# A change to a kernel

A Trainium2 kernel in raw Bass. Each change is traced through the code before it is run; then its result is given, and at the end why.

## The inputs

From the reference program:

~~~python
D_MODEL = 1024
BATCH = 1
SEQ = 256
DEPTH = 2
HG_HEADS = 4
HG_DK = 128
HG_DV = 128
HG_F = HG_HEADS * HG_DK
HG_V = HG_HEADS * HG_DV
HG_CHUNK = 64
SB_HEADS = 8
SB_DH = 64
SB_W = SB_HEADS * SB_DH
SB_BLOCK = 128
PEER_HEADS = 8
PEER_NKEYS = 128
PEER_N = PEER_NKEYS * PEER_NKEYS
PEER_DKEY = 128
PEER_TOPK = 16
PEER_TOK_BLOCK = 16
DN_ALPHA = (2.0 * DEPTH) ** 0.25
DN_BETA = (8.0 * DEPTH) ** -0.25
LN_EPS = 1e-5
RMS_EPS = 1e-6
IN_SIZES = (HG_F, HG_F, HG_V, HG_V, SB_W, SB_W, SB_W, D_MODEL, D_MODEL)
IN_WIDTH = sum(IN_SIZES)
IN_SPLITS = tuple(int(s) for s in np.cumsum(IN_SIZES)[:-1])
GRID_W = 64
CTX_LEN = 256
N_MIXERS = 2
N_HEADS = 16
N_KV_HEADS = 4
HEAD_DIM = D_MODEL // N_HEADS
GROUP = N_HEADS // N_KV_HEADS
Q_DIM = N_HEADS * HEAD_DIM
KV_DIM = N_KV_HEADS * HEAD_DIM
WINDOW = 128
BLOCK = 128
ROPE_THETA = 10000.0
ROPE_QUARTER = HEAD_DIM // 4
CONV_WIDTH = 3
D_FF = 2816
N_MOD = 9
NEG_INF = -1e30
HALF_STEP = 0.5
_drawn_inputs = setup_inputs
def setup_inputs(seed=0):
    out = dict(first_inputs(seed))
    for name, value in second_inputs(seed + 1).items():
        if name != "x":
            out[name + "_2"] = value
    return out
def setup_inputs(seed=0):
    import zlib
    import numpy as np
    out = dict(_drawn_inputs(seed))
    spreads = {}
    factors = {'b_ada': 4.563, 'lb_logits': 8.0, 'hg_norm_g': 32.316, 'attn_sink_2': 8.0}
    for name, (base, spread) in spreads.items():
        noise = np.random.default_rng([zlib.crc32(name.encode()), seed]).standard_normal(out[name].shape)
        drawn = base * np.exp(spread * noise) if base else spread * noise
        out[name] = jnp.asarray(drawn.astype(out[name].dtype))
    for name, factor in factors.items():
        out[name] = (out[name] * factor).astype(out[name].dtype)
    return out
~~~

## The kernel

This version passes the check below. Parts that the changes do not touch are left out, as marked.

~~~python
import math
from contextlib import ExitStack
import numpy as np
import concourse.bass as bass
from concourse import mybir
F32 = mybir.dt.float32
U32 = mybir.dt.uint32
F32R = mybir.dt.float32r
ALU = mybir.AluOpType
ACT = mybir.ActivationFunctionType
AX_X = mybir.AxisListType.X
P = 128
D = 1024
KC = D // P
SEQ = 256
TT = SEQ // P
# ... lines 17 to 22 left out
SB_DH = 64
PEER_HEADS = 8
TOPK = 16
# ... lines 26 to 28 left out
D_FF = 2816
FC = D_FF // P
# ... lines 31 to 34 left out
QUARTERS = 4
QUARTER = 1024
ADA_FIRST = 4
BESIDE_MIXERS = (12, 10)
MOD_BESIDE = 2
# ... lines 40 to 44 left out
V_BMOD = 0
V_LB, V_HGG = 0, 8
V_NG, V_CW = 16, 112
V_LNG, V_LNB = 80, 72
# ... lines 49 to 51 left out
        self.sem = sem
        self.base = 0
    def at(self, k):
        return self.base + k
# ... lines 56 to 61 left out
        self.count.base = self.n
    def wait(self):
        self.eng.wait_ge(self.count.sem, self.n)
    def link(self, ins):
        self.tick(ins)
        self.wait()
# ... lines 68 to 97 left out
        self.name, self.n, self.each, self.cols, self.last = name, n, chunks, cols, last
        self.source, self.split, self.first, self.index = source, split, first, index
# ... lines 100 to 112 left out
        self.order, self.landed_before, self.tiles = order, landed_before, 0
# ... lines 114 to 117 left out
        self.landed, self.hi_made, self.lo_made = landed, hi_made, lo_made
# ... lines 119 to 121 left out
        self.order = []
# ... lines 123 to 125 left out
    def add(self, name, n, chunks, cols, source, split=True, last=None, deep=False):
        first = len(self.order)
        index = sum(g.n for g in self.groups if g.split == split)
# ... lines 129 to 152 left out
    def group(self, after=0):
        at = self.now + after
        return self.groups[at] if 0 <= at < len(self.groups) else None
# ... lines 156 to 171 left out
        at = g.starts(t, 2 * half)
        cols = slice((c0 - at) * g.cols, (c1 - at) * g.cols)
# ... lines 174 to 178 left out
        slot, _ = g.place(t, j, turn)
# ... lines 180 to 222 left out
    def first_tile(self, g):
        return (g, 0) + g.place(0, 0, 0) if g is not None and g.split else None
# ... lines 225 to 228 left out
        before = self.groups[self.groups.index(g) - 1]
# ... lines 230 to 238 left out
    def split_lo(self, dve, tile, quarters=range(QUARTERS)):
        if tile is None:
            return
        g, t, slot, _ = tile
# ... lines 243 to 268 left out
        first, step = cols.start // 512, cols.step // 512
# ... lines 270 to 280 left out
        unit, at = 2 * t + c0 // 4, c0 % 4
# ... lines 282 to 287 left out
def _build(nc, ctx, a, out):
# ... lines 289 to 293 left out
    split_base = nc.sbuf_base
# ... lines 295 to 297 left out
    x_tok = sb("x_tok", [P, TT, D])
    z_tok = sb("z_tok", [P, TT, D])
    y_tok = sb("y_tok", [P, TT, D])
    hT_both = sb("hT", [P, 2, KC, SEQ], F32R)
    hT_hi, hT_lo = hT_both[:, 0], hT_both[:, 1]
    hT = (hT_hi, hT_lo)
    columns_in = sb("columns", [P, COLUMNS])
    vcol = columns_in[:, 0:4 * P].rearrange("p (g n) -> p g n", g=4)
    ident = columns_in[:, 4 * P:5 * P]
# ... lines 307 to 309 left out
    before = sb("before", [P, P])
# ... lines 311 to 316 left out
    scol = sb("scol", [P, KC])
# ... lines 318 to 325 left out
    ps = ctx.enter_context(nc.psum_tensor("ps", [P, 4, 1024], F32))
# ... lines 327 to 330 left out
    def begin_parts(name, size, dt=F32R, side_size=0):
# ... lines 332 to 334 left out
        if side_size:
            side = inner.enter_context(nc.sbuf_tensor(f"side_{name}", [P, side_size], F32))
        parts = None
        if size:
            parts = inner.enter_context(nc.sbuf_tensor(f"parts_{name}", [P, size], dt))
    def begin_stretch(name, arena_size, parts_size, side_size=0):
# ... lines 341 to 343 left out
        arena = outer.enter_context(nc.sbuf_tensor(f"arena_{name}", [P, arena_size], F32))
# ... lines 345 to 347 left out
        at, out_ = 0, []
# ... lines 349 to 362 left out
    lo_made = signal("quarters_split")
    unit_free = [signal(f"unit_free_{u}") for u in range(2)]
    vec_step = signal("vec_step")
# ... lines 366 to 379 left out
    cols_ready = signal("cols_ready")
    halves_landed = [ctx.enter_context(nc.semaphore(f"half_landed_{k}")) for k in range(2 * WeightStream.SLOTS)]
    GR = 8
# ... lines 383 to 414 left out
    hidden_turned = signal("hidden_turned")
# ... lines 416 to 433 left out
    x_added = signal("x_added")
    x_rooted = signal("x_rooted")
    x_normed = signal("x_normed")
    pair_turned = signal("pair_turned")
    pair_modulated = signal("pair_modulated")
    pair_split = signal("pair_split")
    lows_kept = signal("low_halves_kept")
    gates_added = signal("gate_halves_added")
# ... lines 442 to 449 left out
    weights = WeightStream(raw, w_hi, w_lo, w_whole, halves_landed, hi_made, lo_made, used, whole_used)
# ... lines 451 to 469 left out
        up = [w("w_up_a", l), w("w_up_b", l)]
# ... lines 471 to 474 left out
    def add_ffn(name, l, k, split=True):
# ... lines 476 to 480 left out
    def add_conv(name, split=True):
# ... lines 482 to 487 left out
        at = MOD_BESIDE * l
# ... lines 489 to 509 left out
        def _(sp):
            sp.dma_start(columns_in[:], a["columns"]).then_inc(columns_loaded.sem, 16)
            weights.first_loads(sp)
            sp.dma_start(x_tok[:], a["x"][0].rearrange("(t p) d -> p t d", p=P)) \
              .then_inc(tokens_loaded.sem, 16)
        @block.scalar
        def _(act):
            act.wait_ge(columns_loaded.sem, 16)
            act.wait_ge(vec_ready.sem, vec_ready.at(1))
            for k, at in enumerate((V_C, V_C2, V_CCTX)):
                ins = act.activation(cond[:, :, k], vcol[:, 0, at:at + 8], ACT.Silu)
            ins.then_inc(act_ready.sem, 1)
# ... lines 522 to 541 left out
        def _(act):
            s = Steps(act, act_step)
            s.link(act.activation(lbcol[:, 1, 0, :], lbcol[:, 1, 0, :], ACT.Sigmoid, scale=-1.0))
        @block.vector
        def _(dve):
            dve.wait_ge(act_step.sem, act_step.base)
            for l in range(DEPTH):
                dve.tensor_scalar(lbcol[:, l, 1, :], lbcol[:, l, 0, :], -1.0, 1.0,
                                  ALU.mult, ALU.add)
# ... lines 551 to 570 left out
    def blockwise(chunks, blocks):
        for b in range(blocks):
            for c in range(chunks):
                yield c, b
    def order(pe, start, n, blocks, chunk_arrives):
# ... lines 576 to 581 left out
    def project_features(pe, t, bank, x_parts, j=None, turn=None, arrive=None, chunk_arrives=None):
# ... lines 583 to 586 left out
        for start, n, parts in weights.sections(pe, t, j, turn):
            if arrive is not None:
                arrive(pe, start // 2)
            for c, b in order(pe, start, n, g.cols // P, chunk_arrives):
                row = start + c
                mm = product(pe, bank(b), [x[:, row, :] for x in x_parts],
# ... lines 593 to 605 stand in the diff
                pe.matmul(both.rearrange("p (k t) -> p k t", k=2), high[:, c, cols],
                          hT_both[:, :, row, :], start=row == 0, stop=False,
                          skip_group_check=True)
                mm = pe.matmul(both[:, 0:SEQ], low[:, c, cols], hT_hi[:, row, :],
                               start=False, stop=row == last, skip_group_check=True)
# ... lines 611 to 613 left out
    def project_down(pe, t, x_parts, unit):
        for start, n, parts in weights.sections(pe, t, t % 2, t // 2):
            for m in range(TT):
                for c in range(n):
                    group, row = divmod(8 * t + start + c, FC)
# ... lines 619 to 622 left out
    def project_by_token(pe, t, place, x_parts, first):
        g = weights.group()
        last = sum(g.each) - 1
        for m in range(TT):
            for start, n, parts in weights.sections(pe, t, t % 2, t // 2):
                for c in range(n):
                    row = start + c
# ... lines 630 to 635 left out
    def project_tokens(pe, t, place, x_parts, arrive=None, chunk_arrives=None):
        g = weights.group()
        last = sum(g.each) - 1
        for start, n, parts in weights.sections(pe, t, t % 2, t // 2):
            if arrive is not None:
                arrive(pe, start // 2)
            for c, m in order(pe, start, n, TT, chunk_arrives):
                row = start + c
                mm = product(pe, place(m),
                             [x[:, row, m * P:(m + 1) * P] for x in x_parts],
# ... lines 646 to 655 stand in the diff
    def second_tokens(pe, place, x_parts, chunk_arrives):
        for start, n, parts in weights.sections(pe, 0, 0, 0):
            for c in range(n):
                row = start + c
                chunk_arrives(pe, row)
# ... lines 661 to 663 left out
    def blocks_of(unit):
        return lambda b: ps[:, unit, b * SEQ:(b + 1) * SEQ]
    def tiles_of(unit, width=512):
        return lambda m: ps[:, unit, m * 512:m * 512 + width]
# ... lines 668 to 674 left out
    HI_EARLY, LO_EARLY = 3, 2
    def product_wait(eng, t):
        weights.wait_product(eng, t)
    def strip_products(pe, unit, start, part, chunks, columns=cond, opens=True):
# ... lines 679 to 687 left out
        dst, bias = adacol[:, l, :], vcol[:, 0, V_BADA + 48 * l:V_BADA + 48 * (l + 1)]
        row = arena[:, 0:1024].rearrange("k (u n) -> k u n", u=2)
# ... lines 690 to 729 left out
            def _(act):
                def tile(t, j, turn):
                    product_wait(act, t)
                    act.copy(row[:, j, :], ps[:, j, 0:512]).then_inc(mod_rows.sem, 1)
                with_last(n, act, tile)
                weights.split_hi(act, ahead, range(QUARTERS // 2))
# ... lines 736 to 783 left out
            def arrive(pe, chunk):
                pe.wait_ge(pair_split.sem, split_base + chunk // 2 + 1)
            return arrive
        return register
    PIECES = (slice(0, 1), slice(1, 2), slice(2, 4), slice(4, 6), slice(6, 8))
    def piece_of(chunk):
        return next(n for n, at in enumerate(PIECES) if chunk < at.stop)
    def keep_busy(pe, n, to=None):
        to = ps[:, 0, 0:256] if to is None else to
        for _ in range(n):
            pe.matmul(to, ident[:], level_mask[:, 0:2, :].rearrange("p g n -> p (g n)").bitcast(F32),
                      start=True, stop=True)
    def context_norm(scale, shift, gain, full, experts, heads):
        normed = y_tok
# ... lines 798 to 851 left out
        def _(sp):
            weights.feed(sp)
# ... lines 854 to 1017 left out
            def _(sp):
                beside.feed(sp)
# ... lines 1020 to 1182 left out
            def _(pe):
                unit_wait(pe, 1, 0)
                pe.wait_ge(outputs_kept.sem, outputs_kept.at(1))
                project_features(pe, 0, blocks_of(1), hT, arrive=between)
            @block.scalar
            def _(act):
                weights.split_hi(act, ahead)
                product_wait(act, 0)
                act.wait_ge(outputs_split.sem, outputs_split.at(HG_HEADS))
                keep_gate(act, 0)
            weights.turn_to(f"gates{l}")
            @block.sync
            def _(sp):
                weights.feed(sp)
# ... lines 1197 to 1204 left out
            def _(act):
                for t in range(3):
                    split_ahead(act=act, tile=(t, t % 2, t // 2))
                    product_wait(act, t)
                    keep_gate(act, t + 1)
            @block.vector
            def _(dve):
                for t in range(3):
                    split_ahead(dve=dve, tile=(t, t % 2, t // 2))
# ... lines 1214 to 1223 left out
        for t, c0, part in pieces:
# ... lines 1225 to 1253 left out
        def _(sp):
            load_rows(sp, l, 0)
            weights.feed(sp)
# ... lines 1257 to 1278 left out
            def split(pair):
                at = slice(2 * pair, 2 * pair + 2)
                dve.wait_ge(merged_rounded.sem, merged_rounded.at(pair + 1))
                dve.tensor_tensor(hT_lo[:, at, :], own[:, at, :], hT_hi[:, at, :].bitcast(F32),
                                  ALU.subtract).then_inc(merged_split.sem, 1)
# ... lines 1284 to 1302 left out
        split_base = merged_split.base
        for signal_ in (merged, merged_rounded, merged_split):
# ... lines 1305 to 1313 left out
        gain, offset = ln_cols(V_LNG, 1, l, 0), ln_cols(V_LNB, 2, l, 0)
        normed = y_tok
        @block.sync
        def _(sp):
            weights.feed(sp)
# ... lines 1319 to 1324 left out
            def turn(t, c):
                at = c % 4 * SEQ + t * P
                return pe.transpose(ps[:, 2 + c // 4, at:at + P],
                                    normed[:, t, c * P:(c + 1) * P], ident[:])
# ... lines 1329 to 1412 left out
        split_base = pair_split.base
# ... lines 1414 to 1420 left out
        for signal_ in (pair_turned, pair_modulated, pair_split):
            signal_.base += KC // 2
        weights.end()
        def arrive(pe, pair):
            pe.wait_ge(pair_split.sem, split_base + pair + 1)
        return arrive
    def ln_cols(at, group, l, k):
        first = at + (2 * l + k) * KC
# ... lines 1429 to 1604 left out
            def _(sp):
                weights.feed(sp)
            @block.gpsimd
            def _(gp):
                gp.wait_ge(index_made.sem, index_made.at(1))
                experts.fetch(gp, heads)
            @block.tensor
            def _(pe):
                mod_tensor(pe)
# ... lines 1614 to 1715 left out
    HEADS = 2 * TT * PEER_HEADS
# ... lines 1717 to 1739 left out
        def fetch(self, gp, heads, rows_ahead=0):
# ... lines 1741 to 1780 left out
        def use(self, dve, head, first, last, turn=0):
# ... lines 1782 to 1873 left out
    def fetching(block, experts, heads, rows_ahead=0):
        if experts is not None:
            @block.gpsimd
            def _(gp):
                experts.fetch(gp, heads, rows_ahead)
# ... lines 1879 to 1881 left out
    def close_layer(block, l, experts):
        last = l == DEPTH - 1
        first, heads = experts.done, HEADS - experts.done
# ... lines 1885 to 1887 left out
        normed = y_tok
# ... lines 1889 to 1904 left out
        def _(sp):
            load_rows(sp, l, 1)
# ... lines 1907 to 2125 left out
        split_base = pair_split.base
# ... lines 2127 to 2147 left out
        def arrive(pe, chunk):
            pe.wait_ge(pair_split.sem, split_base + piece_of(chunk) + 1)
        return arrive
    def gate_up(name, h, hff, silu, experts, heads):
        weights.begin(f"gu_{name}")
        with nc.Block(no_gpsimd_drain=True) as block:
            @block.sync
            def _(sp):
                weights.feed(sp)
            fetching(block, experts, heads)
            @block.tensor
            def _(pe):
                def tile(t, j, turn):
                    unit_wait(pe, j % 2, turn * 2 + j // 2)
                    project_features(pe, t, blocks_of(j % 2), h, j, turn)
                in_rounds(11, 4, pe, tile)
            @block.scalar
            def _(act):
                def tile(t, j, turn):
                    split_ahead(act=act, tile=(t, j, turn))
                    product_wait(act, t)
# ... lines 2169 to 2173 left out
            def _(dve):
                def tile(t, j, turn):
# ... lines 2176 to 2179 left out
                    dve.tensor_tensor(hff[0][:, bass.ds(t * 512, 512)], silu[:, j, :],
                                      ps[:, j, 512:1024], ALU.mult).then_inc(unit_free[j].sem, 1)
                with_last(11, dve, tile)
        experts.end_phase(heads)
# ... lines 2184 to 2192 stand in the diff
        @block.sync
        def _(sp):
            weights.feed(sp)
        @block.tensor
# ... lines 2197 to 2213 stand in the diff
                        mm = pe.transpose(first_hidden[:, c * SEQ + m * P:c * SEQ + (m + 1) * P],
                                          prod_tokens[:, m, c * P:(c + 1) * P], ident[:])
                mm.then_inc(hidden_turned.sem, 1)
            in_pairs(11, pe, tile, 1)
        @block.scalar
        def _(act):
# ... lines 2220 to 2231 stand in the diff
        def _(dve):
            v = Steps(dve, vec_step)
            start = v.n
            def add_halves(out_, j, first):
                blocks = slice(first, first + 2)
                return dve.tensor_tensor(out_.rearrange("p (b t) -> p b t", t=SEQ),
                                         quads_of(j)[:, blocks, 0, :],
# ... lines 2239 to 2251 stand in the diff
                    dve.tensor_tensor(hff[1][:, 0:512], first_hidden, hff[0][:, 0:512].bitcast(F32),
                                      ALU.subtract).then_inc(hidden_made.sem, 1)
# ... lines 2254 to 2276 stand in the diff
    def gate_columns(dve, gate, gain, weight):
        dve.scalar_tensor_tensor(out=bcol[:], in0=gate, scalar=weight, in1=gain,
                                 op0=ALU.mult, op1=ALU.mult).then_inc(gate_columns_made.sem, 1)
    def gate_row(pe):
        pe.wait_ge(gate_columns_made.sem, gate_columns_made.at(1))
# ... lines 2282 to 2376 stand in the diff
    def root_of_sums(act):
        act.wait_ge(y_summed.sem, y_summed.at(1))
        act.activation(stat[:, 2:4], stat[:, 0:2], ACT.Sqrt, bias=eps[:], scale=1.0 / D) \
           .then_inc(y_rooted.sem, 1)
    def sums_done():
        y_summed.base += 1
        y_rooted.base += 1
        x_added.base += TT
    def sum_squares(dve, parts_y):
        sums = stat[:, 32:40].rearrange("p (t g) -> p t g", g=4)[:, :, 0:parts_y]
        dve.wait_ge(y_squared.sem, y_squared.at(0))
        dve.tensor_reduce(stat[:, 0:2], sums, AX_X, ALU.add).then_inc(y_summed.sem, 1)
    def add_scaled(dve, v):
        dve.wait_ge(y_rooted.sem, y_rooted.at(1))
        v.link(dve.reciprocal(stat[:, 4:6], stat[:, 2:4]))
        for t in range(TT):
            dve.scalar_tensor_tensor(out=x_tok[:, t, :], in0=y_tok[:, t, :],
                                     scalar=stat[:, 4 + t:5 + t], in1=x_tok[:, t, :],
                                     op0=ALU.mult, op1=ALU.add).then_inc(x_added.sem, 1)
    def keep_gated(dve, u, g, width):
        cols = slice(g * width, (g + 1) * width)
# ... lines 2398 to 2411 left out
    def down(name, hff, experts, heads, row, helped=False):
# ... lines 2413 to 2418 left out
            def _(sp):
                weights.feed(sp)
            fetching(block, experts, heads)
            @block.tensor
            def _(pe):
                gate_row(pe)
                for u in range(2):
                    unit_wait(pe, u, 0)
                for t in range(DOWN_TILES):
                    project_down(pe, t, parts, 0)
# ... lines 2429 to 2469 left out
        def _(sp):
            weights.feed(sp)
        @block.tensor
        def _(pe):
            unit_wait(pe, 1, 0)
            for t in range(DOWN_TILES):
                if t < 3:
                    pe.wait_ge(hidden_made.sem, made + min(11, 4 * t + 4))
                project_down(pe, t, parts, 2)
# ... lines 2479 to 2503 left out
            def _(sp):
                weights.feed(sp)
            fetching(block, experts, heads, LATER)
            @block.tensor
            def _(pe):
                gate_row(pe)
                for t in range(2):
                    unit_wait(pe, t, 0)
                    project_tokens(pe, t, tiles_of(t), h)
# ... lines 2513 to 2532 left out
    def token_out(block, name, h, ready=None):
        weights.begin(name)
        @block.sync
        def _(sp):
            weights.feed(sp)
        @block.tensor
        def _(pe):
            for t in range(2):
                project_tokens(pe, t, tiles_of(2 + t), h, arrive=None if t else ready)
        @block.scalar
        def _(act):
            load_root_table(act)
            for t in range(2):
                split_ahead(act=act, tile=(t, t, 0), quarters=range(HI_EARLY if t else QUARTERS))
                product_wait(act, t)
                keep_squares(act, 2 + t, t, 512)
        @block.vector
        def _(dve):
            for t in range(2):
                split_ahead(dve=dve, tile=(t, t, 0), quarters=range(LO_EARLY if t else QUARTERS))
                product_wait(dve, t)
                keep_gated(dve, 2 + t, t, 512)
# ... lines 2555 to 2557 left out
    def context_add(parts_y, experts, heads, taken=0, helped=False):
# ... lines 2559 to 2570 left out
                def _(pe):
                    experts.shared_rows(pe, experts.helped, 0, 1, True)
# ... lines 2573 to 2592 left out
    def finish(block, parts_y):
        @block.scalar
        def _(act):
            root_of_sums(act)
        @block.vector
        def _(dve):
            sum_squares(dve, parts_y)
            add_scaled(dve, Steps(dve, vec_step))
        @block.sync
        def _(sp):
            for t in range(TT):
                sp.wait_ge(x_added.sem, x_added.at(t + 1))
                sp.dma_start(out[0, t * P:(t + 1) * P, :], x_tok[:, t, :]) \
                  .then_inc(stored.sem, 16)
            sp.wait_ge(stored.sem, 16 * TT)
# ... lines 2608 to 2611 left out
        at = V_NG + (l * 6 + k) * KC
        return vcol[:, 3, at:at + KC]
    def context_norm_in(l, k, gain, full, experts, heads):
        context_norm(mod_cols(l, k + 1, 1), lambda c: modcol[:, l, k * KC + c, 1:2],
                     gain_cols(l, gain), full, experts, heads)
    def enter(parts_y, l, k, gain, weight):
        (full,) = carve((KC, SEQ))
        return token_norm(parts_y, mod_cols(l, k + 1, 0), lambda c: modcol[:, l, k * KC + c, 0:1],
                          gain_cols(l, gain), full,
# ... lines 2621 to 2633 stand in the diff
        h, hff = carve((KC, SEQ), (D_FF * TT,), of=parts)
        silu = rows[:, 0, :].rearrange("p (u n) -> p u n", u=2)
        context_norm_in(l, k, gain, h, experts, heads[0])
        gate_up(name, (h,), (hff,), silu, experts, heads[1])
        down(name, (hff,), experts, heads[2], (mod_cols(l, k + 2, 1), gain_cols(l, gain + 1), 0.5),
# ... lines 2639 to 2643 left out
        at = V_CW + k * KC + c
        return vcol[:, 3, at:at + 1]
    def conv_projection(h, b_gate, u, up, experts, heads):
        weights.begin("conv_z")
        with nc.Block(no_gpsimd_drain=True) as block:
            @block.sync
            def _(sp):
                weights.feed(sp)
            fetching(block, experts, heads)
            @block.tensor
            def _(pe):
                for t in range(6):
                    unit_wait(pe, t % 2, t // 2)
                    project_features(pe, t, blocks_of(t % 2), h)
            @block.scalar
            def _(act):
                for t in range(4):
                    product_wait(act, t)
                    dst = b_gate[:, 4 * t:4 * t + 4, :] if t < 2 else u[:, 4 * (t - 2):4 * (t - 1), :]
                    act.copy(dst, ps[:, t % 2, :].rearrange("p (b t) -> p b t", t=SEQ)) \
                       .then_inc(unit_free[t % 2].sem, 1)
# ... lines 2665 to 2682 left out
    def conv_taps(b_gate, up, h, experts, heads):
# ... lines 2684 to 2686 left out
        with nc.Block(no_gpsimd_drain=True) as block:
            fetching(block, experts, heads)
            @block.scalar
            def _(act):
                for c in range(KC):
                    for k in range(3):
                        ins = act.activation(diagonals[:, 3 * c + k, :], ident[:], ACT.Copy,
                                             scale=conv_tap(k, c))
                    ins.then_inc(taps_spread.sem, 1)
# ... lines 2696 to 2720 left out
    def token_conv(block, b_gate, u, up, y, yT, entry):
        weights.begin("conv_x")
        pieces = (slice(0, 4), slice(4, 6), slice(6, 8))
        FIRST = 4
# ... lines 2725 to 2738 stand in the diff
                if n == 1:
                    act.wait_ge(conv_gated.sem, conv_gated.at(1))
                else:
                    act.wait_ge(unit_free[n // 2].sem, unit_free[n // 2].at(4))
                for c in range(pieces[n].start, pieces[n].stop):
                    ins = act.activation(y[:, c, :], up[:, c, 0:SEQ], ACT.Copy, scale=conv_tap(0, c))
                ins.then_inc(conv_tapped.sem, 1)
            def round_(n):
                act.wait_ge(conv_mixed.sem, conv_mixed.at(n + 1))
                act.activation(yT[0][:, pieces[n], :], y[:, pieces[n], :], ACT.Copy) \
# ... lines 2749 to 2754 stand in the diff
                             ps[:, t % 2, :].rearrange("p (b t) -> p b t", t=SEQ)) \
                       .then_inc(unit_free[t % 2].sem, 1)
# ... lines 2757 to 2765 left out
        def _(dve):
# ... lines 2767 to 2783 left out
            def split(n):
                at = pieces[n]
                dve.wait_ge(conv_rounded.sem, conv_rounded.at(n + 1))
                dve.tensor_tensor(yT[1][:, at, :], y[:, at, :], yT[0][:, at, :].bitcast(F32),
                                  ALU.subtract).then_inc(conv_split.sem, 1 if n else 2)
            v.tick(dve.memset(up[:, :, 0:1], 0.0))
# ... lines 2790 to 2800 stand in the diff
            gate_in(0, 4).then_inc(unit_free[0].sem, 1)
            split_ahead(dve=dve, tile=(4, 0, 2), quarters=(3,))
# ... lines 2803 to 2806 left out
            product_wait(dve, 5)
            gate_in(1, 5).then_inc(conv_gated.sem, 1)
            gate_in(2, 5).then_inc(unit_free[1].sem, 1)
            mix(1)
            split_ahead(dve=dve, tile=(5, 1, 2), quarters=(3,))
            split(1)
# ... lines 2813 to 2818 stand in the diff
            signal_.base += len(pieces)
        conv_split.base += FIRST
        weights.end()
        def ready(pe, pair):
            pe.wait_ge(conv_split.sem, split_base + pair + 1)
        return ready
    def conv(block, before):
        begin_stretch("conv_x", 8208, 2 * KC * SEQ)
        b_gate, u, up, y = carve((KC, SEQ), (KC, SEQ), (KC, SEQ + 2), (KC, SEQ))
# ... lines 2828 to 2831 left out
    def context_conv(experts):
        h, b_gate, up = carve((KC, SEQ), (KC, SEQ), (KC, SEQ + 2), of=parts)
# ... lines 2834 to 2856 left out
            def _(sp):
                weights.feed(sp)
# ... lines 2859 to 2870 left out
            def _(act):
                for t in range(2):
                    split_ahead(act=act, tile=(t, t, 0))
# ... lines 2874 to 2899 left out
    def queries_and_keys(block, qk, rot, vx, qkT, cos, sin, tmp, band, sink, entry):
        GROUP = 2 * NKV
        weights.begin("qkv")
        def scale_queries(act, first, unit):
            for t in range(TT):
                ins = act.activation(qk[:, t, first:first + 8, :],
                                     ps[:, unit, t * 512:(t + 1) * 512].rearrange("p (h d) -> p h d", d=HD),
                                     ACT.Copy, scale=HD ** -0.5)
            ins.then_inc(queries_scaled.sem, 1)
# ... lines 2909 to 2920 left out
        def _(sp):
            sp.dma_start(cos, a["k_cos"]).then_inc(loaded.sem, 16)
            sp.dma_start(sin, a["k_sin"]).then_inc(loaded.sem, 16)
# ... lines 2924 to 2930 stand in the diff
                if part == 3:
# ... lines 2932 to 2938 stand in the diff
            turn_heads(pe, NQ)
            project_tokens(pe, 2, tiles_of(3), hT, arrive=first_queries)
            pe.wait_ge(heads_copied.sem, heads_copied.at(2))
        @block.scalar
        def _(act):
            split_ahead(act=act, tile=(0, 0, 0))
            product_wait(act, 0)
# ... lines 2946 to 2955 left out
            product_wait(act, 1)
# ... lines 2957 to 2960 left out
            product_wait(act, 2)
# ... lines 2962 to 2981 left out
        for signal_ in (heads_rotated, heads_turned, heads_copied):
# ... lines 2983 to 2988 left out
        first_tile = weights.first_tile(weights.group())
# ... lines 2990 to 3137 left out
        for signal_ in (scored, peaked, expd, sink_expd, summed):
            signal_.base += STAGES
        queries_scaled.base += 1
        for signal_ in (heads_rotated, heads_turned, heads_copied):
# ... lines 3142 to 3173 left out
        _, gates = carve((4096,), (2 * KC, SEQ))
        o = y_tok[:, 0, :].rearrange("p (t n) -> p t n", t=TT)
        weights.turn_to(f"beside{l}")
        Y, L, S = [ap[:, 0:2 * StickBreaking.WIDTH].rearrange("p (n w) -> p n w", n=2)
                   for ap in (sg.rearrange("p h t -> p (h t)"), y_tok[:, 0, :], y_tok[:, 1, :])]
# ... lines 3179 to 3181 left out
        hf_tok, index, gate, small, rest = carve((TT, D), (TT, PEER_HEADS, TOPK),
                                                 (TT, PEER_HEADS, TOPK), (128,), (8576,))
        index = index.bitcast(U32)
# ... lines 3185 to 3222 left out
    entry = enter(left, 1, 3, 2, 1.0)
# ... lines 3224 to 3278 left out
    def put(g, at, name, part=slice(None)):
# ... lines 3280 to 3318 left out
~~~

## The check

Each version is built for the chip and then run in the instruction-level simulator with its race detector on. The run must end, and the outputs must be finite and agree with the reference within bounds. A version can fail by a data race, a semaphore race, a deadlock, NaN or inf, wrong values, a read of memory that it has not written, or a refusal by the build. The simulator fills memory that was never written with NaN and refuses most reads of bytes that still belong to an earlier tile.

## Change 1, to the kernel above

~~~diff
--- before.py
+++ after.py
@@ -593,13 +593,13 @@
                              [w_[:, c, b * P:(b + 1) * P] for w_ in parts], True,
                              row == 0 and b % 2 == 0, row == last)
             weights.section_done(mm)
-    def project_wide(pe, t, j, turn, chunk_arrives=None, between=None):
+    def project_wide(pe, t, j, turn, between=None):
         g = weights.group()
         last = sum(g.each) - 1
         for start, n, (high, low) in weights.sections(pe, t, j, turn):
             if between is not None and start == KC // 2:
                 between(pe)
-            for c, b in order(pe, start, n, g.cols // P, chunk_arrives):
+            for c, b in blockwise(n, g.cols // P):
                 both = ps[:, 2 * j + b // 2, b % 2 * 512:(b % 2 + 1) * 512]
                 row = start + c
                 cols = slice(b * P, (b + 1) * P)
@@ -646,10 +646,14 @@
                              [w_[:, c, :] for w_ in parts], False,
                              row == 0, row == last)
             weights.section_done(mm)
-    def first_tokens(pe, place, x_parts):
+    def first_tokens(pe, place, x_parts, chunk_arrives=None, beside=None):
         for start, n, parts in weights.sections(pe, 0, 0, 0):
             for c in range(n):
                 row = start + c
+                if chunk_arrives is not None:
+                    chunk_arrives(pe, row)
+                if beside is not None and row == KC - 2:
+                    beside(pe)
                 mm = product(pe, place, [x[:, row, 0:P] for x in x_parts],
                              [w_[:, c, :] for w_ in parts], False, row == 0, row == KC - 1)
         return mm
@@ -2184,9 +2188,9 @@
         act_ready.base += 11
         units_used(11)
         weights.end()
-    def token_gate_up(block, name, hff, silu, prod, gate, up, lows, arrive, row_kept, by_token):
+    def token_gate_up(block, name, hff, silu, prod, gate, up, lows, entry):
         weights.begin(f"gu_{name}")
-        wide_first = 0 if by_token else 1
+        arrive_first, turn_second, arrive_second, row_kept = entry
         in_tokens = ps[:, 0, :].rearrange("p (m n) -> p m n", m=TT)
         silu_tokens, prod_tokens = [ap[:, 0, :].rearrange("p (m n) -> p m n", m=TT) for ap in (silu, prod)]
         first_hidden = ps[:, 1, 0:512]
@@ -2197,17 +2201,19 @@
         def _(pe):
             def tile(t, j, turn):
                 unit_wait(pe, j, turn)
-                if row_kept is not None and isinstance(t, int) and t == 0:
-                    row_kept(pe)
-                if by_token and isinstance(t, int) and t == 0:
-                    second_tokens(pe, in_tokens[:, 1], hT, arrive)
+                if isinstance(t, int) and t == 0:
+                    if arrive_first is not None:
+                        first_tokens(pe, in_tokens[:, 0], hT, arrive_first, turn_second)
+                    second_tokens(pe, in_tokens[:, 1], hT, arrive_second)
                     return
-                if by_token and isinstance(t, int) and t == 1:
+                if isinstance(t, int) and t == 1:
                     project_wide(pe, t, j, turn, between=turn_hidden)
                     pe.wait_ge(hidden_made.sem, hidden_made.at(1))
                     return
-                project_wide(pe, t, j, turn, arrive if isinstance(t, int) and t == 0 else None)
+                project_wide(pe, t, j, turn)
             def turn_hidden(pe):
+                if row_kept is not None:
+                    row_kept(pe)
                 pe.wait_ge(unit_free[0].sem, unit_free[0].at(2))
                 for c in range(2):
                     for m in range(TT):
@@ -2220,12 +2226,12 @@
             def tile(t, j, turn):
                 split_ahead(act=act, tile=(t, j, turn))
                 product_wait(act, t)
-                if by_token and isinstance(t, int) and t == 0:
+                if isinstance(t, int) and t == 0:
                     act.activation(silu_tokens, in_tokens[:, :, 0:256], ACT.Silu).then_inc(act_ready.sem, 1)
                     return
                 act.copy(lows[:, j].rearrange("p (b t) -> p b t", t=SEQ), quads_of(j)[:, :, 1, :]) \
                    .then_inc(lows_kept.sem, 1)
-                act.wait_ge(gates_added.sem, gates_added.at(wide_first) + t)
+                act.wait_ge(gates_added.sem, gates_added.at(0) + t)
                 act.activation(silu[:, j, :], gate[:, j, :], ACT.Silu).then_inc(act_ready.sem, 1)
             with_last(11, act, tile, 1)
         @block.vector
@@ -2239,13 +2245,13 @@
                                          lows[:, j].rearrange("p (b t) -> p b t", t=SEQ)[:, blocks, :],
                                          ALU.add)
             def tile(t, j, turn):
-                if by_token and isinstance(t, int) and t == 0:
+                if isinstance(t, int) and t == 0:
                     split_ahead(dve=dve, tile=(t, j, turn))
                     dve.wait_ge(act_ready.sem, act_ready.at(1))
                     dve.tensor_tensor(prod_tokens, silu_tokens, in_tokens[:, :, 256:512], ALU.mult) \
                        .then_inc(unit_free[0].sem, 1)
                     return
-                if by_token and isinstance(t, int) and t == 1:
+                if isinstance(t, int) and t == 1:
                     split_ahead(dve=dve, tile=(t, j, turn), quarters=range(2))
                     dve.wait_ge(hidden_turned.sem, hidden_turned.at(1))
                     v.link(dve.tensor_copy(hff[0][:, 0:512], first_hidden))
@@ -2254,23 +2260,23 @@
                     split_ahead(dve=dve, tile=(t, j, turn), quarters=range(2, QUARTERS))
                 else:
                     split_ahead(dve=dve, tile=(t, j, turn))
-                dve.wait_ge(lows_kept.sem, lows_kept.at(wide_first) + t)
+                dve.wait_ge(lows_kept.sem, lows_kept.at(0) + t)
                 add_halves(gate[:, j, :], j, 0).then_inc(gates_added.sem, 1)
                 add_halves(up[:, j, :], j, 2).then_inc(unit_free[j].sem, 1)
                 at = bass.ds(t * 512, 512)
                 dve.wait_ge(act_ready.sem, act_ready.at(1) + t)
                 dve.wait_ge(unit_free[j].sem, turn + unit_free[j].at(2))
-                v.n = start + 2 * t - 1 + wide_first
+                v.n = start + 2 * t - 1
                 v.link(dve.tensor_tensor(prod[:, j, :], silu[:, j, :], up[:, j, :], ALU.mult))
                 v.link(dve.tensor_copy(hff[0][:, at], prod[:, j, :]))
                 dve.tensor_tensor(hff[1][:, at], prod[:, j, :], hff[0][:, at].bitcast(F32),
                                   ALU.subtract).then_inc(hidden_made.sem, 1)
             with_last(11, dve, tile, 1)
-            vec_step.base = start + 21 + wide_first
+            vec_step.base = start + 21
         act_ready.base += 11
-        lows_kept.base += 10 + wide_first
-        gates_added.base += 10 + wide_first
-        hidden_turned.base += 1 - wide_first
+        lows_kept.base += 10
+        gates_added.base += 10
+        hidden_turned.base += 1
         hidden_made.base += 11
         units_used(11)
         weights.end()
@@ -2282,95 +2288,103 @@
         broadcast_row(pe, lambda c: bcol[:, c:c + 1], 3).then_inc(pe_done.sem, 1)
     def token_norm(parts_y, scale, shift, gain, full, gate):
         normed = y_tok
+        normed_base, turned_base = x_normed.base, pair_turned.base
+        def turn_tile(pe, t):
+            for pair in range(KC // 2):
+                if pair % 2 == 0:
+                    pe.wait_ge(x_normed.sem, normed_base + 2 * t + pair // 2 + 1)
+                for c in (2 * pair, 2 * pair + 1):
+                    at = c % 4 * SEQ + t * P
+                    mm = pe.transpose(ps[:, 2 + c // 4, at:at + P],
+                                      normed[:, t, c * P:(c + 1) * P], ident[:])
+                mm.then_inc(pair_turned.sem, 1)
         def register(block):
-            split_first = weights.first_tile(weights.group()) if parts_y else None
+            split_first = weights.first_tile(weights.group())
             @block.tensor
             def _(pe):
-                if parts_y:
-                    keep_busy(pe, 3)
+                keep_busy(pe, 3)
                 pe.wait_ge(gate_columns_made.sem, gate_columns_made.at(1))
                 broadcast_row(pe, lambda c: bcol[:, c:c + 1], 1).then_inc(gate_row_made.sem, 1)
-                def turn(t, c):
-                    at = c % 4 * SEQ + t * P
-                    return pe.transpose(ps[:, 2 + c // 4, at:at + P],
-                                        normed[:, t, c * P:(c + 1) * P], ident[:])
                 keep_busy(pe, 3)
-                pe.wait_ge(x_normed.sem, x_normed.at(1))
-                for c in range(KC):
-                    turn(0, c)
-                for pair in range(KC // 2):
-                    if pair % 2 == 0:
-                        pe.wait_ge(x_normed.sem, x_normed.at(2 + pair // 2))
-                    for c in (2 * pair, 2 * pair + 1):
-                        mm = turn(1, c)
-                    mm.then_inc(pair_turned.sem, 1)
-                keep_busy(pe, 1)
+                turn_tile(pe, 0)
+            @block.gpsimd
+            def _(gp):
+                g, t, _, _ = split_first
+                gp.wait_ge(lo_made.sem, g.index * QUARTERS + LO_EARLY)
+                weights.split_lo(gp, split_first, range(LO_EARLY, QUARTERS))
             @block.scalar
             def _(act):
-                if parts_y:
-                    root_of_sums(act)
+                root_of_sums(act)
                 weights.split_hi(act, split_first, range(HI_EARLY, QUARTERS))
                 s_ = Steps(act, act_step)
                 for t in range(TT):
-                    if parts_y:
-                        act.wait_ge(x_added.sem, x_added.at(t + 1))
+                    act.wait_ge(x_added.sem, x_added.at(t + 1))
                     s_.link(act.activation(rows[:, 1 + t, :], x_tok[:, t, :], ACT.Square,
                                            accum_out=stat[:, 8 + t:9 + t]))
                     act.activation(stat[:, 10 + t:11 + t], stat[:, 8 + t:9 + t], ACT.Sqrt,
                                    bias=eps[:], scale=1.0 / D).then_inc(x_rooted.sem, 1)
+                act.wait_ge(cols_ready.sem, cols_ready.at(1))
+                for t in range(TT):
+                    for at in PIECES:
+                        if at.start % 2 == 0:
+                            act.wait_ge(pair_turned.sem,
+                                        turned_base + t * (KC // 2) + at.start // 2 + 1)
+                        for c in range(at.start, at.stop):
+                            first = c % 4 * SEQ + t * P
+                            ins = act.activation(full[:, c, t * P:(t + 1) * P],
+                                                 ps[:, 2 + c // 4, first:first + P],
+                                                 ACT.Identity, bias=shift(c), scale=scol[:, c:c + 1])
+                        ins.then_inc(pair_modulated.sem, 1)
                 act.wait_ge(gate_row_made.sem, gate_row_made.at(1))
                 act.copy(rows[:, 0, :], ps[:, 1, :]).then_inc(gate_row_kept.sem, 1)
-                act.wait_ge(cols_ready.sem, cols_ready.at(1))
-                for at in PIECES:
-                    if at.start % 2 == 0:
-                        act.wait_ge(pair_turned.sem, pair_turned.at(at.start // 2 + 1))
-                    for c in range(at.start, at.stop):
-                        ins = act.activation(full[:, c, :],
-                                             ps[:, 2 + c // 4, c % 4 * SEQ:(c % 4 + 1) * SEQ],
-                                             ACT.Identity, bias=shift(c), scale=scol[:, c:c + 1])
-                    ins.then_inc(pair_modulated.sem, 1)
             @block.vector
             def _(dve):
                 v = Steps(dve, vec_step)
-                if parts_y:
-                    sum_squares(dve, parts_y)
+                sum_squares(dve, parts_y)
                 gate_columns(dve, *gate)
                 dve.scalar_tensor_tensor(out=scol[:], in0=scale, scalar=1.0, in1=gain,
                                          op0=ALU.add, op1=ALU.mult).then_inc(cols_ready.sem, 1)
-                if parts_y:
-                    add_scaled(dve, v)
-                for t in range(TT):
+                add_scaled(dve, v)
+                def normalise(t):
                     dve.wait_ge(x_rooted.sem, x_rooted.at(t + 1))
                     v.link(dve.reciprocal(stat[:, 12 + t:13 + t], stat[:, 10 + t:11 + t]))
-                    for part in range(1 + t):
-                        n = D // (1 + t)
-                        dve.tensor_scalar(normed[:, t, part * n:(part + 1) * n],
-                                          x_tok[:, t, part * n:(part + 1) * n],
+                    for part in range(2):
+                        cols = slice(part * (D // 2), (part + 1) * (D // 2))
+                        dve.tensor_scalar(normed[:, t, cols], x_tok[:, t, cols],
                                           stat[:, 12 + t:13 + t], None, ALU.mult) \
                            .then_inc(x_normed.sem, 1)
-                for n, at in enumerate(PIECES):
-                    dve.wait_ge(pair_modulated.sem, pair_modulated.at(n + 1))
-                    v.link(dve.tensor_copy(hT_hi[:, at, :], full[:, at, :]))
-                    dve.tensor_tensor(hT_lo[:, at, :], full[:, at, :], hT_hi[:, at, :].bitcast(F32),
-                                      ALU.subtract).then_inc(pair_split.sem, 1)
-                weights.split_lo(dve, split_first, range(LO_EARLY, QUARTERS))
+                def split(t, pieces):
+                    at_tile = slice(t * P, (t + 1) * P)
+                    for n in pieces:
+                        at = PIECES[n]
+                        dve.wait_ge(pair_modulated.sem, pair_modulated.at(t * len(PIECES) + n + 1))
+                        v.link(dve.tensor_copy(hT_hi[:, at, at_tile], full[:, at, at_tile]))
+                        dve.tensor_tensor(hT_lo[:, at, at_tile], full[:, at, at_tile],
+                                          hT_hi[:, at, at_tile].bitcast(F32),
+                                          ALU.subtract).then_inc(pair_split.sem, 1)
+                normalise(0)
+                split(0, (0, 1, 2))
+                normalise(1)
+                split(0, (3, 4))
+                split(1, range(len(PIECES)))
             split_base, kept_base = pair_split.base, gate_row_kept.base
-            if parts_y:
-                sums_done()
+            sums_done()
             gate_columns_made.base += 1
             cols_ready.base += 1
             gate_row_made.base += 1
             gate_row_kept.base += 1
             x_rooted.base += TT
-            x_normed.base += 1 + TT
-            pair_turned.base += KC // 2
+            x_normed.base += 2 * TT
+            pair_turned.base += TT * (KC // 2)
             for signal_ in (pair_modulated, pair_split):
-                signal_.base += len(PIECES)
-            def arrive(pe, chunk):
-                pe.wait_ge(pair_split.sem, split_base + piece_of(chunk) + 1)
+                signal_.base += TT * len(PIECES)
+            def arrive(t):
+                def chunk_arrives(pe, chunk):
+                    pe.wait_ge(pair_split.sem, split_base + t * len(PIECES) + piece_of(chunk) + 1)
+                return chunk_arrives
             def row_kept(pe):
                 pe.wait_ge(gate_row_kept.sem, kept_base + 1)
-            return arrive, row_kept
+            return arrive(0), lambda pe: turn_tile(pe, 1), arrive(1), row_kept
         return register
     def load_root_table(act):
         act.activation(stat[:, 60:61], eps[:], ACT.Sqrt)
@@ -2621,13 +2635,13 @@
                           (mod_cols(l, k + 2, 0), gain_cols(l, gain + 1), weight))
     def ffn(block, name, parts_y, l, k, gain, closing=None):
         if closing:
-            arrive, row_kept = closing(block), None
+            entry = None, None, closing(block), None
         begin_stretch(f"ffn_{name}", 6144, 2 * D_FF * TT)
         hff = carve((D_FF * TT,), (D_FF * TT,), of=parts)
         silu, prod, gate, up, lows = carve((2, 512), (2, 512), (2, 512), (2, 512), (2, 1024))
         if not closing:
-            arrive, row_kept = enter(parts_y, l, k, gain, 0.5)(block)
-        token_gate_up(block, name, hff, silu, prod, gate, up, lows, arrive, row_kept, bool(closing))
+            entry = enter(parts_y, l, k, gain, 0.5)(block)
+        token_gate_up(block, name, hff, silu, prod, gate, up, lows, entry)
         token_down(block, name, hff)
         return 2
     def context_ffn(name, l, k, gain, experts, heads, helped=False):
@@ -2725,14 +2739,29 @@
         @block.sync
         def _(sp):
             weights.feed(sp)
-        arrive, row_kept = entry(block)
+        arrive_first, turn_second, arrive_second, row_kept = entry(block)
+        in_tokens = ps[:, 0, :].rearrange("p (m n) -> p m n", m=TT)
+        gate_tokens = y[:, 0:4, :].rearrange("p c t -> p (c t)").rearrange("p (m n) -> p m n", m=TT)
         @block.tensor
         def _(pe):
+            def turn_gate(pe, section):
+                if section != 2:
+                    return
+                pe.wait_ge(unit_free[0].sem, unit_free[0].at(2))
+                for c in range(4):
+                    for m in range(TT):
+                        mm = pe.transpose(ps[:, 2, c * SEQ + m * P:c * SEQ + (m + 1) * P],
+                                          gate_tokens[:, m, c * P:(c + 1) * P], ident[:])
+                mm.then_inc(hidden_turned.sem, 1)
             for t in range(6):
                 unit_wait(pe, t % 2, t // 2)
+                if t == 0:
+                    first_tokens(pe, in_tokens[:, 0], hT, arrive_first, turn_second)
+                    second_tokens(pe, in_tokens[:, 1], hT, arrive_second)
+                    continue
                 if t == 1:
                     row_kept(pe)
-                project_features(pe, t, blocks_of(t % 2), hT, chunk_arrives=None if t else arrive)
+                project_features(pe, t, blocks_of(t % 2), hT, arrive=turn_gate if t == 1 else None)
         @block.scalar
         def _(act):
             def first_tap(n):
@@ -2749,6 +2778,9 @@
                    .then_inc(conv_rounded.sem, 1)
             for t in range(5):
                 split_ahead(act=act, tile=(t, t % 2, t // 2))
+                if t == 0:
+                    product_wait(act, 0)
+                    act.copy(gate_tokens, in_tokens).then_inc(unit_free[0].sem, 1)
                 if t in (2, 3):
                     product_wait(act, t)
                     act.copy(u[:, 4 * (t - 2):4 * (t - 1), :],
@@ -2790,11 +2822,12 @@
             v.tick(dve.memset(up[:, :, SEQ + 1:SEQ + 2], 0.0))
             for t in range(4):
                 split_ahead(dve=dve, tile=(t, t % 2, t // 2))
-                if t < 2:
-                    product_wait(dve, t)
-                    dve.tensor_copy(b_gate[:, 4 * t:4 * t + 4, :],
-                                    ps[:, t % 2, :].rearrange("p (b t) -> p b t", t=SEQ)) \
-                       .then_inc(unit_free[t % 2].sem, 1)
+                if t == 1:
+                    dve.wait_ge(hidden_turned.sem, hidden_turned.at(1))
+                    dve.tensor_copy(b_gate[:, 0:4, :], ps[:, 2, :].rearrange("p (b t) -> p b t", t=SEQ))
+                    product_wait(dve, 1)
+                    dve.tensor_copy(b_gate[:, 4:8, :], ps[:, 1, :].rearrange("p (b t) -> p b t", t=SEQ)) \
+                       .then_inc(unit_free[1].sem, 1)
             split_ahead(dve=dve, tile=(4, 0, 2), quarters=(0, 1, 2))
             product_wait(dve, 4)
             v.wait()
@@ -2813,6 +2846,7 @@
             mix(2)
             split(2)
         split_base = conv_split.base
+        hidden_turned.base += 1
         units_used(6)
         conv_gated.base += 1
         for signal_ in (conv_tapped, conv_mixed, conv_rounded):
@@ -2924,7 +2958,7 @@
             sp.dma_start(band, a["k_band"]).then_inc(loaded.sem, 16)
             sp.dma_start(sink, a["attn_sink_2"].to_broadcast([P, NQ])).then_inc(loaded.sem, 16)
             weights.feed(sp)
-        arrive, row_kept = entry(block)
+        arrive_first, turn_second, arrive_second, row_kept = entry(block)
         @block.tensor
         def _(pe):
             def first_queries(pe, part):
@@ -2932,7 +2966,8 @@
                     pe.wait_ge(heads_rotated.sem, heads_rotated.at(2))
                     pe.wait_ge(heads_copied.sem, heads_copied.at(1))
                     turn_heads(pe, 0)
-            project_tokens(pe, 0, tiles_of(0), hT, chunk_arrives=arrive)
+            first_tokens(pe, ps[:, 0, 0:512], hT, arrive_first, turn_second)
+            second_tokens(pe, ps[:, 0, 512:1024], hT, arrive_second)
             row_kept(pe)
             project_tokens(pe, 1, tiles_of(1), hT)
             pe.wait_ge(heads_rotated.sem, heads_rotated.at(1))
~~~

### Trace

1. Hunks in order.
- `project_wide` loses `chunk_arrives` and loops with `blockwise`.
- `first_tokens` gains `chunk_arrives` and `beside`, the latter at row 6.
- `token_gate_up`: the by-token path becomes the only one; `row_kept` moves into `turn_hidden`; `lows_kept`, `gates_added`, `hidden_turned` and `vec_step` get fixed counts.
- `token_norm`: per-tile transposes into `ps` units 2 and 3, modulation and split per tile; `x_normed`, `pair_turned`, `pair_modulated`, `pair_split` bases change; GpSimd makes the last low quarters (`lo_made`); the gate-row copy comes last on ACT.
- `ffn` passes `entry`.
- `token_conv`: tile 0 by token into `y[:, 0:4]`, transposed into unit 2, copied to `b_gate`; uses `hidden_turned`.
- `queries_and_keys`: tile 0 through `first_tokens` and `second_tokens`.

2. Counts in `token_norm`. `normalise(t)` increments `x_normed` twice, so 4 in all, matching `x_normed.base += 2 * TT`. `turn_tile` waits for base+1 and +2 (t=0), then +3 and +4 (t=1); each half of 512 columns holds chunks 0-3 or 4-7, as pairs 0-1 and 2-3 need. `pair_turned` gets 4 per tile, 8 in all. `PIECES` has 5 entries, so `pair_modulated` and `pair_split` get 10. The late call of `turn_tile(pe, 1)` uses `normed_base`, captured before the base moves. These counts agree.

3. Does tile 1's transpose collide with ACT's reads of tile 0? Tile 0 and tile 1 of a chunk share a bank: chunk 0 uses columns 0:128 and 128:256 of bank 4. The Trainium skill's PSUM page makes any two engines on one bank and quadrant an error. `beside(pe)` runs at row 6 after `chunk_arrives(pe, 6)`, which waits for `split_base + 0 + 4 + 1`, five splits. Each split followed its `pair_modulated`, so ACT has read all of tile 0. During tile 1, pair 0 is bank 4, pair 1 bank 5, pair 2 bank 6, pair 3 bank 7, and ACT waits for a whole pair. Piece `slice(1, 2)` has no wait of its own but shares pair 0. No bank is shared at once.

4. Can this circle wait on itself? PE turns tile 0, then rows 0-5 wait for pieces 0-3. DVE runs `normalise(0)`, splits 0-2, `normalise(1)`, splits 3-4. `normalise(1)` needs `x_rooted` 2, which ACT issues before any modulation, from `x_added` 2, which `add_scaled` gives before `normalise(0)`. `turn_second` needs `x_normed` 3 and 4, issued before split 3. `split(1)` follows. No cycle.

5. `hT` in halves. PE reads columns 0:128 in `first_tokens`, while DVE's `split(1, ...)` writes 128:256. Second-tile rows wait for `split_base + 5 + piece + 1`. `project_wide` without arrivals reads all of `hT` for t=1, after PE itself waited for piece 4 of tile 1. Closed.

6. GpSimd and `lo_made`. `gp.wait_ge(lo_made.sem, g.index * QUARTERS + LO_EARLY)` lets it start after DVE's two early quarters (`range(LO_EARLY ...)` in `token_out`). Can DVE's increments for tile 1 be mistaken for GpSimd's? DVE reaches `split_ahead` of tile 0 after `split(1, ...)`, hence after PE's `turn_second`. That is called inside row 6, after `weights.sections` has yielded the last section of tile 0. A product over rows 6 and 7 needs the low part, so the wait for the fourth quarter stands before that yield; the body of `sections` is left out, so this rests on its working for quarters. On that reading DVE's next increment follows GpSimd's last. GpSimd needs only raw weights and high quarters, the fourth from `split_hi(act, split_first, range(HI_EARLY, QUARTERS))`, which does not wait for it. The operands are SBUF weights; no PSUM is touched. The body of `split_lo` is also left out.

7. Units in `token_gate_up`. Tile 0 uses banks 0 and 1; tile 1 with j=1 writes units 2 and 3. ACT's last read there preceded the last tile-1 split, which `second_tokens` waited for. The gate row lies in unit 1, read late by ACT. Its first overwrite is `first_hidden = ps[:, 1, 0:512]` in `turn_hidden`, now after `row_kept(pe)`. ACT's copy waits for `gate_row_made`, issued before `turn_tile(pe, 0)`, and follows modulation that needs only tile 1's transposes. No deadlock.

8. Counts there: t=1 waits `lows_kept.at(0) + 1`, the first increment; 10 tiles give 10. `v.n` is start+1 at t=1 after the single link of the hidden copy, start+3 at t=2, start+19 before t=10, ending at start+21. `act_ready.at(1) + t` is base+2 at t=1, the second silu. They match.

9. Does `full` get overwritten early? If `enter`'s carve starts at the arena's front, it spans `silu` and `prod`, floats 0 to 2047. The first writer, `silu_tokens`, follows `product_wait(act, t)` for tile 0, which needs every row of `second_tokens`, thus every split. `gate`, `up` and `lows` begin at 2048 or later. Closed by that product wait.

10. Conv, tile 0. ACT's `act.copy(gate_tokens, in_tokens)` reads unit 0 and raises `unit_free[0]` to at(2), replacing DVE's former increment. Tile 2 and tile 4 give at(3) and at(4), so `first_tap(0)`'s wait keeps its meaning. PE `turn_gate` at `start // 2 == 2` waits for at(2); ACT got there after tile 0 only, so PE is not awaited in a circle. Transposes put feature chunk c, tokens m into `ps[:, 2, c*SEQ + m*P]`, the layout copied to `b_gate[:, 0:4, :]`. Unit 2 was last read by modulation, already done. The open accumulation of tile 1 is in unit 1, different banks.

11. `y[:, 0:4]` is later overwritten by ACT's `first_tap(0)`. It waits for `unit_free[0].at(4)`, after `gate_in(0, 4)`, after DVE's wait on `hidden_turned`; PE has read `gate_tokens` by then. The first `b_gate` copy carries no increment. The next DVE copy increments `unit_free[1]`, and the Trainium skill's PSUM page calls VectorE's queue strict FIFO. A strict queue alone would not prove its result visible, but the following copy's completion comes behind it, PE's tile 3 waits for it, and `product_wait(dve, 4)` brings that back to DVE before use. Writing `b_gate` over `full` follows DVE's wait on `hidden_turned`, which PE raises after `second_tokens` has waited for every split.

12. Gate row in SBUF. Previously the copy to `rows[:, 0, :]` preceded modulation, giving later readers an order. Now PE's `row_kept` precedes tile 1's later products in all three users, and DVE waits for those products before `keep_gated`. Ordered. In `queries_and_keys`, `row_kept(pe)` stands before `project_tokens(pe, 1, tiles_of(1), hT)`; tile 0's two halves go to banks 0 and 1 as `tiles_of(0)` did.

13. `parts_y` guards vanish. With a falsy value `root_of_sums` would wait for increments never made. `ffn` reaches `enter` only without `closing`; callers' values are left out, except `enter(left, ...)`. Nothing printed shows a zero.

14. The riskiest access is tile 1's transpose into banks holding tile 0, closed by `chunk_arrives(pe, row)` before `beside(pe)`. Next is GpSimd's share of `lo_made`, ordered by the same point and resting partly on left-out stream code. No fault is established; the forecast is a pass.

Verdict before the run: it passes the check (chance of passing: 82 in 100).

### Result

The version passed the check. It also gave the right result on a Trainium2 chip.

## Why change 1 passed

A near version failed with a data race:

~~~text
PsumBankConflict: PSUM bank conflict (core 0): PE WRITE(ps) and the earlier Activation READ(ps) both use PSUM bank 7, partitions 0-31, and nothing orders them: the earlier instruction is Activation instruction #900 and engine PE is only synchronized with Activation instructions through #898.
Prior Instruction I-18974 : ACT Activation out=[dt.float32@arena_conv_x_set+1792:[[8208, 128], [1, 128]]] in=[dt.float32@ps_set+3840:[[4096, 128], [1, 128]], dt.float32@modcol_set+62:[[288, 128], [1, 1]], dt.float32@scol_set+7:[[8, 128], [1, 1]], 0] func=ActivationFunctionType.Identity  update:S[pair_modulated]++1
[cut]
~~~

From that version to this one:

~~~diff
--- before.py
+++ after.py
@@ -651,8 +651,8 @@
             for c in range(n):
                 row = start + c
+                if chunk_arrives is not None:
+                    chunk_arrives(pe, row)
                 if beside is not None and row == KC - 2:
                     beside(pe)
-                if chunk_arrives is not None:
-                    chunk_arrives(pe, row)
                 mm = product(pe, place, [x[:, row, 0:P] for x in x_parts],
                              [w_[:, c, :] for w_ in parts], False, row == 0, row == KC - 1)
~~~

It could most easily break where PE turns token tile 1 into the `ps` banks from which ACT still modulates tile 0, since both tiles of a chunk share a bank. In `first_tokens`, `chunk_arrives(pe, row)` stands before `beside(pe)`. At row 6 `piece_of(6)` is 4, so PE waits for `split_base + 5`. The fifth split waits for the fifth `pair_modulated`, which follows ACT's reads of chunks 6 and 7. All of tile 0 has then been read before `turn_tile(pe, 1)` writes.

The near version called `beside(pe)` first. PE's last arrival wait was then row 5's, for piece 3 (`split_base + 4`), which covers chunks 0 to 5 only. The transposes' own `x_normed` waits do not cover ACT's reads of chunks 6 and 7.

The message shows exactly that. ACT reads `ps` at 3840 = 3 * 1024 + 768, chunk 7 of tile 0 in bank 7, with `scol` offset 7. It is #900, while PE knows ACT only through #898, two reads earlier: consistent with chunk 5, the last of piece 3.

The deciding rule is in the Trainium skill's PSUM page and in the message: two engines on one bank and quadrant must be ordered, even at different columns.

The trace in hindsight. The forecast was right. Step 3 decided it: it placed both tiles of a chunk in one bank and found that row 6 waits for five splits before `beside(pe)`, the very order the near version lacked. One side claim is false: step 13 says that with a falsy `parts_y` `root_of_sums` would wait for increments never made, but `sum_squares` now runs unconditionally too and raises `y_summed`, so that wait would be met; a zero would instead make the slice `0:parts_y` of `sums` empty. The forecast did not depend on it. Step 6 rested on the left-out bodies of `sections` and `split_lo`; step 13 on left-out callers; the pass settles both for this run in the simulator. Step 9 assumed that the carve begins at the arena's front. The message's output offset 1792 = 7 * 256 confirms that for the conv stretch, and makes it likely for the FFN. The separately reported chip run gave the right result.

To carry over. When a helper is called amid arriving chunks and rewrites PSUM banks another engine reads, check which arrival wait stands before the call and whether it covers every read of those banks, whatever the columns.
